# A change to a kernel

A Trainium2 kernel in raw Bass. Each change is traced through the code before it is run; then its result is given, and at the end why.

## The inputs

From the reference program:

~~~python
D_MODEL = 1024
BATCH = 1
SEQ = 512
DEPTH = 2
ATTN_WIDTH = D_MODEL // 2
RNN_WIDTH = D_MODEL - ATTN_WIDTH
DIFF_HEAD_DIM = 64
N_DIFF_HEADS = ATTN_WIDTH // (2 * DIFF_HEAD_DIM)
V_HEAD_DIM = 2 * DIFF_HEAD_DIM
ROT_DIM = DIFF_HEAD_DIM // 4
ROPE_THETA = 500000.0
LRU_BLOCK = 64
N_LRU_BLOCKS = RNN_WIDTH // LRU_BLOCK
CONV_WIDTH = 4
LRU_C = 8.0
D_FF = 4 * D_MODEL
PLE_DIM = 256
Q_BLOCK = 128
EPS = 1e-6
IN_WIDTH = 3 * ATTN_WIDTH + 2 * RNN_WIDTH
GRID_W = 64
CTX_LEN = 256
N_MIXERS = 3
F32 = jnp.float32
M_EXPAND = 2
M_DI = M_EXPAND * D_MODEL
M_HEADDIM = 64
M_NH = M_DI // M_HEADDIM
M_NG = 8
M_HPG = M_NH // M_NG
M_NS = 128
M_CONV_W = 5
M_CHUNK = 128
M_CONV_CH = M_DI + 2 * M_NG * M_NS
M_IN = M_DI + M_CONV_CH + 2 * M_NH
A_HEADDIM = 64
A_NH = D_MODEL // A_HEADDIM
A_NKV = 4
A_REP = A_NH // A_NKV
A_W = A_NH * A_HEADDIM
A_KW = A_NKV * A_HEADDIM
A_IN = 2 * A_W + 2 * A_KW
A_QBLOCK = 128
ROPE_BASE = 10000.0
S_DI = D_MODEL
S_GROUP = 16
S_NG = S_DI // S_GROUP
def setup_inputs(seed=0):
    out = dict(first_inputs(seed))
    for name, value in second_inputs(seed + 1).items():
        if name != "x":
            out[name + "_2"] = value
    return out
def setup_inputs(seed=0):
    import zlib
    import numpy as np
    out = dict(_drawn_inputs(seed))
    spreads = {}
    factors = {'lam_q': 4.287,
     'b_gate_a': 8.0,
     'b_gate_x': 8.0,
     'g_ple': 7.429,
     'ctx_2': 4.517,
     'norm_w_2': 6.307,
     'final_norm_w_2': 23.142,
     'm_conv_b_2': 7.127,
     'm_d_2': 200.0,
     'm_norm_w_2': 8.0,
     'a_q_norm_2': 8.0,
     'a_k_norm_2': 8.0}
    for name, (base, spread) in spreads.items():
        noise = np.random.default_rng([zlib.crc32(name.encode()), seed]).standard_normal(out[name].shape)
        drawn = base * np.exp(spread * noise) if base else spread * noise
        out[name] = jnp.asarray(drawn.astype(out[name].dtype))
    for name, factor in factors.items():
        out[name] = (out[name] * factor).astype(out[name].dtype)
    return out
~~~

## The kernel

This version passes the check below. Parts that the changes do not touch are left out, as marked.

~~~python
import math
from contextlib import ExitStack
import numpy as np
import concourse.bass as bass
from concourse import mybir
F32 = mybir.dt.float32
F32R = mybir.dt.float32r
BF16 = mybir.dt.bfloat16
I32 = mybir.dt.int32
ALU = mybir.AluOpType
ACT = mybir.ActivationFunctionType
AX = mybir.AxisListType
P = 128
DEPTH = 2
D = 1024
KB = D // P
S = 512
TILE = 2048
TM = 256
# ... lines 20 to 32 left out
CTX = 256
T = CTX + S
HALF = T // 2
GROUPS, HPG, HD, NS = 8, 4, 64, 128
MDI = GROUPS * HPG * HD
CHUNK = 128
NC = T // CHUNK
CTX_CHUNKS = CTX // CHUNK
TAPS, CW = 5, T + 2
KVH, REP = 4, 4
QH = KVH * REP
T_LAYERS = DEPTH * LAYER_TILES
# ... lines 45 to 50 stand in the diff
TWO_PI_1, TWO_PI_2 = 6.28125, 0.0019350051879882812
TWO_PI_3 = 2 * math.pi - TWO_PI_1 - TWO_PI_2
MAGIC = 12582912.0
def sbuf_map(nc, top):
    base = 16 * 1024 + 128
    def at(name, kib, shape, dt=F32):
        return nc.alloc_sbuf_tensor_at(name, shape, dt, offset=base + int(kib * 1024))
    return at
class Chain:
    def __init__(self, eng, sem, base=0):
        self.eng, self.sem, self.base, self.n = eng, sem, base, 0
    def __call__(self, ins):
        self.n += 1
        ins.then_inc(self.sem, 1)
        self.eng.wait_ge(self.sem, self.base + self.n)
def build(nc, io, stage=2):
    NT = io["wstream"].shape[0]
    at = sbuf_map(nc, None)
    wraw = at("wraw", 0, [P, 2, TILE])
    whi = at("whi", 16, [P, 2, TILE], F32R)
    wlo = at("wlo", 32, [P, 2, TILE], F32R)
# ... lines 72 to 89 left out
    ident = at("ident", 202, [P, P])
# ... lines 91 to 99 left out
    misc = at("misc", 206.75, [P, 16])
# ... lines 101 to 123 left out
    inhi = at("inhi", 48, [P, KB, T], F32R)
    inlo = at("inlo", 72, [P, KB, T], F32R)
# ... lines 126 to 141 left out
    xte = at("xte", 147.375, [P, NC, 2, HPG, HD])
    wdec = at("wdec", 184.375, [P, HPG, P])
    offs = at("offs", 186.375, [P, 2, HPG, HD])
    stmp = at("stmp", 188.375, [P, HPG, HD])
    acc = at("acc", 189.375, [P, T])
    rs2 = at("rs2", 186.375, [P, T])
    tab = at("tab", 192.375, [P, 10 * NC, 32])
# ... lines 149 to 156 left out
    tabg = at("tabg", 205.5, [P, 10 * NC, HPG])
    cpg = at("cpg", 206.4375, [P, 24])
    mng = at("mng", 206.5625, [P, 2])
    dtw = [at(f"dtw{i}", 174 + 1.5 * i, [P, NC, 64]) for i in range(8)]
# ... lines 161 to 167 stand in the diff
    cosT = at("cosT", 190, [P, S])
    sinT = at("sinT", 192, [P, S])
    rt2 = at("rt2", 194, [P, 2, S])
    bones = at("bones", 198, [P, P])
# ... lines 172 to 190 stand in the diff
    hfin = at("hfin", 120, [P, KB, S])
    hspill = nc.dram_tensor("hspill", (P, KB, T), F32, kind="Internal").ap() if stage > 1 else None
    ps = nc.alloc_psum_tensor("ps", [P, 8, 512], F32)
    TWO = lambda s: ps[:, 2 * s:2 * s + 2, :]
    def sem(name):
        return nc.alloc_semaphore(name)
    wfree, wsplit, tile_done, pool_go, wraw_read = (sem(n) for n in (
        "wfree", "wsplit", "tile_done", "pool_go", "wraw_read"))
    wland = [sem(f"wland{i}") for i in range(2)]
    cst = sem("cst_loaded")
    init_a, init_d = sem("init_a"), sem("init_d")
    layer_go = sem("layer_go")
    lw = [sem(f"layer_weights{i}") for i in range(2)]
# ... lines 204 to 208 left out
    Ls = {n: sem("L_" + n) for n in LN}
    lo_num, hi_num = Ls[LN[0]].num, Ls[LN[-1]].num
    assert hi_num - lo_num == len(LN) - 1
    out_s = sem("out_stored")
    ld2, ldc, spill, ld3, ldm = sem("params2_loaded"), sem("ctx_loaded"), sem("residual_dma"), sem("att_tables"), sem("d_loaded")
    a2, d2 = sem("act_step2"), sem("dve_step2")
    n_sq, n_ss, n_rt, n_rs, n_x = sem("norm_squares"), sem("norm_sums"), sem("norm_root"), sem("norm_rstd"), sem("norm_x")
    in_v = sem("in_scaled")
    in_t, in_hi, in_lo = sem("in_normed"), sem("in_hi"), sem("in_lo")
    dt_p, dt_a, dt_d = sem("dt_pe"), sem("dt_act"), sem("dt_dve")
    blk_ps = sem("block_sums")
    z_t, z_rd, x_rd, o_rd = sem("z_tanh"), sem("z_read"), sem("conv_in_read"), sem("out_read")
    cv_c, cv_t, cv_r, pads = sem("conv_done"), sem("conv_tanh"), sem("conv_silu"), sem("pads_zero")
    pre_ps, tok_r, ck_r, tabg_r = sem("tokens_turned"), sem("tokens_held"), sem("C_held"), sem("group_tables")
    xte_r, st_ps, sc_r, scan_r = sem("x_to_end"), sem("chunk_states"), sem("states_held"), sem("states_scanned")
    la_ps, ex_r, off_ps, offs_r = sem("log_decay"), sem("decay"), sem("off_sums"), sem("off_held")
    W_r, y_ps, y_rd = sem("weights_ready"), sem("y_sums"), sem("y_read")
    uh_r, u_r, sqz_r, acc_r2 = sem("u_hi"), sem("u_ready"), sem("y_squares"), sem("y_squares_added")
# ... lines 227 to 238 stand in the diff
    PREV_B = [SLOT_B[1], None, SLOT_B[3], SLOT_B[4], SLOT_B[5], SLOT_B[0]]
    CREDIT = 2
    def first_tile(l):
        return l * LAYER_TILES
# ... lines 243 to 246 left out
    def _(sp):
        for dst, name in ((h, "x"), (cvec, "cvec"), (lpall, "lparams")):
            sp.dma_start(dst[:, :, :], io[name]).then_inc(cst, 16)
        for dst, a, b in ((ident, 0, 128), (rperm, 128, 256), (misc, 256, 272), (maskf, 272, 400)):
# ... lines 251 to 267 left out
    def _(pool):
        pool.sem_inc(wfree, CREDIT)
        with pool.Fori(0, NT // 2) as i:
            for s in range(2):
                pool.wait_ge(wland[s], i * 16 + 16)
                pool.wait_ge(tile_done, i * 2 + (s + 1))
# ... lines 274 to 277 left out
                for n in range(PIECES):
                    c = slice(n * (TILE // PIECES), (n + 1) * (TILE // PIECES))
                    pool.wait_ge(wraw_read, i * 2 * PIECES + (s * PIECES + n + 1))
                    ins = pool.tensor_tensor(wlo[:, s, c], wraw[:, s, c], whi[:, s, c].bitcast(F32), ALU.subtract)
# ... lines 282 to 289 left out
    def _(pe):
# ... lines 291 to 371 left out
            def rope(m):
                n = rope_n[0]
                rope_n[0] += 1
                pe.wait_ge(L["rope_rd"], n - 1) if n >= 2 else pe.wait_ge(L["gate_t"], 8)
                pe.wait_ge(L["proj_r"], m // 2 + 1)
                pe.matmul(ps[:, 6 + n % 2, :], rperm[:, :], proj[:, m, :], start=True, stop=True
                          ).then_inc(L["rope_ps"], 1)
# ... lines 379 to 390 left out
            def scores(n):
                hd, qb = units[n]
                p, w = n % 2, (qb + 1) * P
                if n < 2:
                    pe.wait_ge(L["v_r"], 2 * n + 2)
                else:
                    pe.wait_ge(L["exp_r"], 2 * (n - 1))
                pe.wait_ge(L["rope_r"], 8)
                for c in range(2):
                    q = proj[64 * c:64 * c + 64, Q0 + hd, qb * P:(qb + 1) * P]
                    pe.matmul(ps[:, 2 * p + c, 0:w], q, proj[64 * c:64 * c + 64, K0 + hd, 0:w], start=True, stop=False)
                    mm = pe.matmul(ps[:, 2 * p + c, qb * P:w], identb[:, :], maskb[:, :], start=False, stop=True)
                mm.then_inc(L["qk_r"], 1)
# ... lines 404 to 486 left out
        def done_wait(k):
            pe.wait_ge(tile_done, k + (1 + CREDIT))
# ... lines 489 to 501 left out
        def dense(s, off, width, src, kbs, last, q, read, kwait=None, parts=(0, 1)):
            hi, lo = src
            if read:
                read()
            N = 3 * len(kbs)
            for group_of in ([parts] if len(parts) == 2 else [[x] for x in parts]):
                n = 0
                for i, kb in enumerate(kbs):
                    if kwait:
                        kwait(kb)
                    c = off(i)
                    for a, b in ((whi, hi), (wlo, hi), (whi, lo)):
                        for half in group_of:
                            mm = pe.matmul(ps[0:width, q + half, 0:HALF], a[:, s, c:c + width],
                                           b[:, kb, half * HALF:(half + 1) * HALF], start=(n == 0), stop=(n == N - 1))
                        n += 1
            if 1 in parts:
                mm.then_inc(tile_done if last else blk_ps, 1)
        IN, U = (inhi, inlo), (uh, ul)
        EIGHT = range(KB)
        def wait_split(k):
            pe.wait_ge(wsplit, k + 1)
# ... lines 524 to 544 left out
        def group(g, last):
# ... lines 546 to 627 left out
            dense(T_G0 % 2, lambda i: i * TM + P, P, IN, EIGHT, True, 2, lambda: pe.wait_ge(z_rd, g * 2 + 1))
# ... lines 629 to 640 left out
            for j in range(KB):
                if j >= 2:
                    read = lambda: pe.wait_ge(o_rd, g * 8 + (8 + j - 1))
                elif last:
# ... lines 645 to 647 left out
                dense((T_G0 + k) % 2, lambda i: i * D + j * P, P, U, range(2), j == KB - 1, 2 - 2 * (j % 2), read)
# ... lines 649 to 652 left out
        pe.wait_ge(y_rd, 6 * GROUPS + 6)
        for half in range(2):
            mm = pe.matmul(ps[:, 6 + half, 0:HALF], ones[:, :], acc[:, half * HALF:(half + 1) * HALF],
                           start=True, stop=True)
# ... lines 657 to 669 stand in the diff
            read()
            q = 2 * (unit % 2)
            order = [(m, kb) for kb in EIGHT for m in range(2)]
            if not kwait:
                order.sort(key=lambda x: x[0])
            for m, kb in order:
                if kwait and m == 0:
                    kwait(kb)
                c = kb * TM + m * P
                for i, (a, b) in enumerate(((whi, hi), (wlo, hi), (whi, lo))):
                    mm = pe.matmul(ps[:, q + m, :], a[:, k % 2, c:c + P], b[:, kb, t0:t0 + S],
# ... lines 681 to 783 stand in the diff
        L = Ls
        A = act.activation
        act.wait_ge(cst, CST)
        A(small[:, 0:16], cvec[:, :, :].rearrange("p a b -> p (a b)"), ACT.Tanh, scale=0.5).then_inc(init_a, 1)
# ... lines 788 to 791 left out
        A(ropeC[:, :], ropeC[:, :], ACT.Sin, scale=-1.0, bias=misc[:, 2:3]).then_inc(init_a, 1)
        act.wait_ge(init_d, INIT_D)
        with act.Fori(0, DEPTH) as l:
            st = Chain(act, L["a_step"])
            def tile_wait(k):
                act.wait_ge(tile_done, l * LAYER_TILES + (k + 1 + CREDIT))
# ... lines 798 to 801 left out
            A(small[:, 8:12], small[:, 4:8], ACT.Exp, scale=-1.0).then_inc(L["lsa"], 1)
            def rounded(j, g):
                for b in (2 * j, 2 * j + 1):
                    A(uhi[:, b, :], h[:, b, :], ACT.Copy, scale=lp[:, g + b:g + b + 1]).then_inc(L["uhi_r"], 1)
            def squared(n, j, tmp):
# ... lines 807 to 810 left out
                A((tmp if j else acc2)[:, :, :], h[:, 2 * j:2 * j + 2, :], ACT.Square).then_inc(L["sq_r"], 1)
# ... lines 812 to 815 left out
            def norm_root(n):
# ... lines 817 to 819 left out
                A(rstd[:, :], ps[:, 4, :], ACT.Sqrt, scale=1.0 / D, bias=misc[:, 0:1]).then_inc(L["sqrt_r"], 1)
# ... lines 821 to 845 left out
            for n in range(8):
                act.wait_ge(L["gate_ps"], n + 1)
                A((ga if n < 4 else gi)[:, n % 4, :], ps[:, 6 + n % 2, :], ACT.Tanh, scale=0.5,
                  bias=small[:, 16 + n:17 + n]).then_inc(L["gate_t"], 1)
# ... lines 850 to 862 left out
            def exps(n):
# ... lines 864 to 867 left out
                for c in range(2):
                    A(pexp[:, p, c, 0:w], ps[:, 2 * p + c, 0:w], ACT.Exp, bias=small[:, 44 + 2 * p + c:45 + 2 * p + c],
                      accum_out=small[:, 48 + 2 * p + c:49 + 2 * p + c]).then_inc(L["exp_r"], 1)
            def head_out(hd):
# ... lines 872 to 925 left out
        def done_wait(k):
            act.wait_ge(tile_done, k + (1 + CREDIT))
        def halves(x):
            return x.rearrange("p (a n) -> p a n", a=2)
        for dst, src in ((p2[:, :], io["params2"]), (triF[:, :], io["consts2"][:, 0:128]),
                         (triB[:, :], io["consts2"][:, 128:256]),
                         (masktmp[:, :, :].rearrange("p a b -> p (a b)"), io["consts2"][:, 256:512]),
                         (drow[:, :], io["m_d"].partition_broadcast(P)),
                         (arow[:, :], io["m_a_log"].partition_broadcast(P))):
# ... lines 935 to 999 left out
        def group(g, last):
            kt = g * G_TILES + T_G0
            blk0 = g * 10 + 2
# ... lines 1003 to 1018 left out
            for c in range(NC):
                act.wait_ge(st_ps, g * 6 + (c + 1))
                q = 4 + (c + 2) % 4
                for slots, d in ((SLOT_F, 0), (SLOT_B, 1)):
                    if c in slots:
                        ins = A(ast[:, slots[c], :], ps[:, q, d * 256:(d + 1) * 256], ACT.Copy)
                ins.then_inc(sc_r, 1)
            def decays(c):
# ... lines 1027 to 1029 left out
                for d in range(2):
                    for r in range(HPG):
                        ins = A(ebuf[:, d, r, :], ps[:, 4 + d, r * P:(r + 1) * P], ACT.Exp,
                                bias=tabg[:, K_NB + 2 * c + d, r:r + 1])
                ins.then_inc(ex_r, 1)
            def u_hi(half):
                act.wait_ge(y_rd, g * 6 + (6 + 3 * half + 3))
                for m in range(2):
                    ins = A(uh[:, m, half * HALF:(half + 1) * HALF], zs[:, m, half * HALF:(half + 1) * HALF],
# ... lines 1039 to 1056 left out
            act.wait_ge(tile_done, kt + CREDIT)
            u_hi(0)
            u_hi(1)
            A(sqz[:, :, :], zs[:, :, :], ACT.Square).then_inc(sqz_r, 1)
# ... lines 1061 to 1070 left out
        root(3, halves(rs2[:, :]), both, 1.0 / MDI)
        act.wait_ge(n_rt, 3)
        for dst, src in ((bones, io["consts2"][:, 512:640]), (perm2, io["consts2"][:, 640:768]),
                         (cosT, io["axial"][0]), (sinT, io["axial"][1])):
            act.dma_start(dst[:, :], src).then_inc(ld3, 16)
        for j in range(4):
            act.wait_ge(n_x, KB + 2 * j + 2)
            A(sq4[:, 2 * j:2 * j + 2, :], oacc[:, 2 * j:2 * j + 2, :], ACT.Square).then_inc(n_sq, 1)
# ... lines 1079 to 1178 stand in the diff
            A(sqb[:, 2 * n:2 * n + 2, 0:S], oacc[:, 2 * n:2 * n + 2, CTX:T], ACT.Square).then_inc(n_sq, 1)
        root(5, rs5[:, :], ps[:, 6, :], 1.0 / D)
    @block.vector
    def _(dve):
        L = Ls
        V = dve
        st = Chain(dve, init_d)
        st(V.memset(ones[:, :], 1.0))
        dve.wait_ge(cst, CST)
        st(V.tensor_copy(identb[:, :], ident[:, :]))
        st(V.tensor_copy(maskb[:, :], maskf[:, :]))
        st(V.tensor_copy(angt[0][:, :], posi[:, :]))
        st(V.tensor_scalar(angt[0][:, :], angt[0][:, :], misc[:, 1:2], None, ALU.mult))
        st(V.tensor_scalar(angt[1][:, :], angt[0][:, :], 1.0 / (2 * math.pi), MAGIC, ALU.mult, ALU.add))
        st(V.tensor_scalar(angt[1][:, :], angt[1][:, :], MAGIC, None, ALU.subtract))
        for part in (TWO_PI_1, TWO_PI_2, TWO_PI_3):
            st(V.scalar_tensor_tensor(out=angt[0][:, :], in0=angt[1][:, :], scalar=-part, in1=angt[0][:, :],
# ... lines 1196 to 1200 left out
        st(V.scalar_tensor_tensor(out=cv, in0=small[:, 0:16], scalar=1.0, in1=cv, op0=ALU.add, op1=ALU.mult))
# ... lines 1202 to 1206 left out
        with dve.Fori(0, DEPTH) as l:
            st = Chain(dve, L["d_step"])
            def tile_wait(k):
                dve.wait_ge(tile_done, l * LAYER_TILES + (k + 1 + CREDIT))
# ... lines 1211 to 1252 left out
            def conv(b):
# ... lines 1254 to 1256 left out
                for i in (1, 2, 3):
                    ins = V.scalar_tensor_tensor(out=xc[:, b, i:], in0=x[:, 0:S - i], scalar=tap(3 - i),
# ... lines 1259 to 1305 left out
            def rope(m, scale):
                n = rope_n[0]
                rope_n[0] += 1
                dve.wait_ge(L["rope_ps"], n + 1)
                V.scalar_tensor_tensor(out=rtmp[:, n % 2, :], in0=ps[:, 6 + n % 2, :], scalar=scale, in1=ropeS[:, :],
                                       op0=ALU.mult, op1=ALU.mult).then_inc(L["rope_rd"], 1)
                st(V.scalar_tensor_tensor(out=proj[:, m, :], in0=proj[:, m, :], scalar=scale, in1=ropeC[:, :],
                                          op0=ALU.mult, op1=ALU.mult))
                dve.wait_ge(L["rope_rd"], n + 1)
                V.tensor_tensor(proj[:, m, :], proj[:, m, :], rtmp[:, n % 2, :], ALU.add).then_inc(L["rope_r"], 1)
# ... lines 1316 to 1403 left out
        def done_wait(k):
            dve.wait_ge(tile_done, k + (1 + CREDIT))
        def halves(x):
            return x.rearrange("p (a n) -> p a n", a=2)
        st = Chain(dve, d2)
# ... lines 1409 to 1459 left out
        dt(V.scalar_tensor_tensor(out=tab[:, K_G:K_G + 2 * NC, :].rearrange("p (c d) r -> p c (d r)", d=2),
                                  in0=dtw[2][:, :, :], scalar=-1.0, in1=arow[:, :].unsqueeze(1).broadcast_to([P, NC, 64]),
                                  op0=ALU.mult, op1=ALU.mult))
# ... lines 1463 to 1512 left out
        def group(g, last):
# ... lines 1514 to 1568 left out
            def u_lo(half):
                dve.wait_ge(uh_r, g * 2 + (half + 1))
                for m in range(2):
                    cols = slice(half * HALF, (half + 1) * HALF)
                    ins = V.scalar_tensor_tensor(out=ul[:, m, cols], in0=zs[:, m, cols], scalar=mng[:, m:m + 1],
# ... lines 1574 to 1609 left out
            def squares(m):
                dve.wait_ge(sqz_r, g + 1)
                ins = V.tensor_tensor(acc[:, :], acc[:, :], sqz[:, m, :], ALU.add)
# ... lines 1613 to 1653 left out
        for b in range(KB):
            st(V.tensor_tensor(oacc[:, b, :], oacc[:, b, :], rs2[:, :], ALU.mult))
            for t0, t1, c in SEG:
                ins = V.scalar_tensor_tensor(out=oacc[:, b, t0:t1], in0=oacc[:, b, t0:t1], scalar=modv[0][:, 16 + b, c:c + 1],
                                             in1=hback[:, b, t0:t1], op0=ALU.mult, op1=ALU.add)
            ins.then_inc(n_x, 1)
        dve.wait_ge(n_x, 2 * KB)
        norm_gain(1)
        recip(4, rs2[:, :])
        make_in(1, oacc)
        dve.wait_ge(rsh_r, 1)
        for m in range(2):
# ... lines 1666 to 1763 stand in the diff
            for m in range(2):
                b = 2 * j + m
                ins = V.scalar_tensor_tensor(out=oacc[:, b, CTX:T], in0=ps[:, 2 * (j % 2) + m, :],
                                             scalar=modv[1][:, 16 + b, 0:1], in1=oacc[:, b, CTX:T],
                                             op0=ALU.mult, op1=ALU.add)
            ins.then_inc(hf_r, 1)
        dve.wait_ge(hf_r, 4)
        recip(5, rs5[:, :])
        for b in range(KB):
            V.scalar_tensor_tensor(out=hfin[:, b, :], in0=oacc[:, b, CTX:T], scalar=p2[:, C2_FN + b:C2_FN + b + 1],
# ... lines 1774 to 1779 left out
def softplus(V, st, out, e, z, z2, p):
    st(V.tensor_scalar(z, e, 2.0, None, ALU.add))
    st(V.reciprocal(z, z))
# ... lines 1783 to 1786 left out
        st(V.scalar_tensor_tensor(out=p, in0=p, scalar=1.0 / n, in1=z2, op0=ALU.add, op1=ALU.mult))
    st(V.scalar_tensor_tensor(out=p, in0=p, scalar=1.0, in1=z, op0=ALU.add, op1=ALU.mult))
# ... lines 1789 to 1803 left out
    for half in (0, 64):
# ... lines 1805 to 1845 left out
def second_tiles(i):
    w, out = i["m_in_w_2"][0], cut_wide(i["m_out_w_2"][0])
    conv0 = MDI
    b0, c0, dt0 = 2 * MDI, 2 * MDI + GROUPS * NS, 2 * MDI + 2 * GROUPS * NS
# ... lines 1850 to 1894 left out
    half = 32
# ... lines 1896 to 1940 left out
~~~

## The check

Each version is built for the chip and then run in the instruction-level simulator with its race detector on. The run must end, and the outputs must be finite and agree with the reference within bounds. A version can fail by a data race, a semaphore race, a deadlock, NaN or inf, wrong values, a read of memory that it has not written, or a refusal by the build. The simulator fills memory that was never written with NaN and refuses most reads of bytes that still belong to an earlier tile.

## Change 1, to the kernel above

~~~diff
--- before.py
+++ after.py
@@ -45,6 +45,7 @@
 T_DT, T_XS0, T_BC0, T_G0 = (T_LAYERS + n for n in range(4))
 G_TILES = 4
 T_ATT = T_G0 + G_TILES * GROUPS - 2
+UNITS = QH * 4
 C2_GF, C2_NW, C2_MB, C2_FN, C2_CP, C2_MN, C2_DTB, C2_QN, C2_KN = 0, 8, 24, 72, 80, 272, 288, 289, 290
 NP2 = 291
 K_G, K_NB, K_EXLA, K_TE, K_DEC = (2 * NC * n for n in range(5))
@@ -161,7 +162,7 @@
     dtT = at("dtT", 171, [64, T])
     qb_ = at("qb", 120, [P, KB, S])
     kf = at("kf", 136, [P, 2, T])
-    vf = at("vf", 142, [P, 2, T])
+    vtok2 = at("vtok2", 142, [P, NC, 256])
     gs = at("gs", 148, [P, KB, S])
     qsq = at("qsq", 164, [P, KB, S])
     ksq = at("ksq", 180, [P, 2, T])
@@ -172,19 +173,16 @@
     perm2 = at("perm2", 198.5, [P, P])
     ohi = at("ohi", 48, [P, KB, S], F32R)
     olo = at("olo", 64, [P, KB, S], F32R)
-    vtok2 = at("vtok2", 80, [P, NC, 256])
-    vaug = at("vaug", 86, [P, NC, P])
-    kk = at("kk", 89, [64, T])
-    nmx = at("nmx", 92, [P, 2, 4, 2])
-    nm4 = at("nm4", 92.125, [P, 2, 4])
-    K1 = [at(f"K1{i}", 164 + 6 * i, [P, T], F32R) for i in range(2)]
-    K2 = [at(f"K2{i}", 167 + 6 * i, [P, T], F32R) for i in range(2)]
-    Q1 = [at(f"Q1{i}", (176, 180, 142)[i], [P, S], F32R) for i in range(3)]
-    Q2 = [at(f"Q2{i}", (178, 182, 144)[i], [P, S], F32R) for i in range(3)]
-    qq = at("qq", 146, [64, S])
-    K2z = [at(f"K2z{i}", (198, 92.5)[i], [P, T], F32R) for i in range(2)]
-    pT2 = at("pT2", 184, [P, NC, S])
-    osum = at("osum", 196, [P, S])
+    pexp2 = [at(f"pexp2{i}", 80 + 3 * i, [P, T]) for i in range(2)]
+    pTu = [at(f"pTu{i}", (86, 89, 92, 189)[i], [P, NC, P]) for i in range(4)]
+    nm = at("nm", 95, [P, 4])
+    rsum = at("rsum", 95.0625, [P, 16])
+    rrec = at("rrec", 95.125, [P, 2, 8])
+    Q1 = [[at(f"Q1{i}{n}", 164 + 6 * i + 2 * n, [P, S], F32R) for n in range(2)] for i in range(2)]
+    QL = [at(f"QL{i}", 168 + 6 * i, [P, S], F32R) for i in range(2)]
+    kk = at("kk", 176, [64, T])
+    K1 = [at(f"K1{i}", (180, 192)[i], [P, T], F32R) for i in range(2)]
+    K2 = [[at(f"K2{i}{n}", (183, 195)[i] + 3 * n, [P, T], F32R) for n in range(2)] for i in range(2)]
     hback = at("hback", 120, [P, KB, T])
     sq4 = at("sq4", 144, [P, KB, T])
     rs5 = at("rs5", 190, [P, S])
@@ -227,12 +225,12 @@
     a_rd, g_t, g_rd, ln_r, rsh_r = sem("kvq_read"), sem("g_tanh"), sem("g_read"), sem("head_log"), sem("head_rstd")
     qn_r, rp_ps, rp_rd, rp_r = sem("qk_normed"), sem("rope2_sums"), sem("rope2_read"), sem("rope2_done")
     ssh, vt_ps, vt_r = sem("head_sums"), sem("v_turned"), sem("v_held")
-    k_hi, k_lo, q_hi, q_lo, va_r = sem("k_hi"), sem("k_lo"), sem("q_hi"), sem("q_lo"), sem("v_of_head")
-    s_ps, mx_r, mx_ps, mxh_r, mxl_r = sem("scores"), sem("max_ready"), sem("max_row"), sem("max_hi"), sem("max_lo")
-    sT_ps, p_r2, o_ps, o_ev, oy2 = sem("scoresT"), sem("probs"), sem("head_out"), sem("head_out_read"), sem("o_gated")
+    k_hi, k_lo, q_hi, q_lo = sem("k_hi"), sem("k_lo"), sem("q_hi"), sem("q_lo")
+    s_ps, mx_r, rs_r, rs_ps = sem("scores"), sem("max_ready"), sem("sum_recips"), sem("sum_rows")
+    tA_ps, tB_ps, tA_r, tB_r = sem("probs_turned_a"), sem("probs_turned_b"), sem("probsT_a"), sem("probsT_b")
+    p_r2, o_ps, o_ev, oy2 = sem("probs"), sem("head_out"), sem("head_out_read"), sem("o_gated")
     oh_r, ol_r, hf_r, fin = sem("o_hi"), sem("o_lo"), sem("final_h"), sem("final_out")
     g_step, h_step = sem("group_step"), sem("heads_step")
-    mxf_r = sem("head_max_ready")
     SLOT_F = {0: 0, 1: 1, 2: 2, 3: 3, 4: 4}
     SLOT_B = {0: 5, 1: 6, 3: 7, 4: 8, 5: 9}
     PREV_F = [None, 0, 1, 2, 3, 4]
@@ -657,13 +655,21 @@
         mm.then_inc(n_ss, 1)
         norm_sums(4, 3, sq4, T)
         pe.wait_ge(o_rd, 8 * GROUPS + 8)
-        for m, k in ((0, 0), (1, 0), (0, 1), (1, 1)):
-            if m == 0:
-                wait_split(T_ATT + k)
-            u = 2 * k + m
-            dense((T_ATT + k) % 2, lambda i: i * TM + m * P, P, IN, EIGHT, m == 1, 2 * m,
-                  (lambda: pe.wait_ge(a_rd, u - 1)) if u >= 2 else None,
-                  (lambda kb: pe.wait_ge(in_lo, KB + kb + 1)) if u == 0 else None)
+        wait_split(T_ATT)
+        for m in range(2):
+            dense(T_ATT % 2, lambda i: i * TM + m * P, P, IN, EIGHT, m == 1, 2 * m, None,
+                  (lambda kb: pe.wait_ge(in_lo, KB + kb + 1)) if m == 0 else None)
+        pe.wait_ge(n_rt, 4)
+        wait_split(T_ATT + 1)
+        for c in range(NC):
+            if c >= 4:
+                pe.wait_ge(vt_r, c - 3)
+            cs = slice(c * P, (c + 1) * P)
+            for kb in EIGHT:
+                for i, (a, w) in enumerate(((inhi, whi), (inhi, wlo), (inlo, whi))):
+                    mm = pe.matmul(ps[:, 4 + c % 4, 0:TM], a[:, kb, cs], w[:, (T_ATT + 1) % 2, kb * TM:(kb + 1) * TM],
+                                   start=(kb == 0 and i == 0), stop=(kb == KB - 1 and i == 2))
+            mm.then_inc(vt_ps if c < NC - 1 else tile_done, 1)
         def lat_tile(k, unit, src, t0, read, kwait=None):
             hi, lo = src
             wait_split(k)
@@ -681,103 +687,116 @@
                                    start=(kb == 0 and i == 0), stop=(kb == KB - 1 and i == 2))
             mm.then_inc(tile_done, 1)
         def q_tile(j):
-            lat_tile(T_ATT + 2 + j, j, IN, CTX, lambda: pe.wait_ge(a_rd, 3 + j))
+            lat_tile(T_ATT + 2 + j, j, IN, CTX, lambda: pe.wait_ge(a_rd, j + 1))
+        def g_tile(j):
+            lat_tile(T_ATT + 6 + j, j, IN, CTX,
+                     lambda: pe.wait_ge(a_rd, 5 + j) if j < 2 else pe.wait_ge(g_rd, j - 1))
         def head_sums_q(b0):
-            pe.wait_ge(a_rd, 4 + b0 // 2 + 2)
-            pe.wait_ge(ln_r, 1 + b0 // 4)
+            pe.wait_ge(a_rd, 2 + b0 // 2 + 2)
+            pe.wait_ge(ln_r, 1) if b0 == 0 else pe.wait_ge(rp_rd, 4)
             for b in range(4):
                 mm = pe.matmul(ps[:, 4 + b, :], bones[:, :], qsq[:, b0 + b, :], start=True, stop=True)
             mm.then_inc(ssh, 1)
+        def rope_turn(n):
+            if n < 4:
+                pe.wait_ge(ln_r, 2)
+            elif n < 8:
+                pe.wait_ge(ln_r, 3)
+            else:
+                pe.wait_ge(rp_rd, n - 3)
+            pe.wait_ge(qn_r, 1 if n < 2 else 2 + (n - 2) // 4)
+            src = kf[:, n, CTX:T] if n < 2 else qb_[:, n - 2, :]
+            pe.matmul(ps[:, 4 + n % 4, :], perm2[:, :], src, start=True, stop=True).then_inc(rp_ps, 1)
         q_tile(0)
         q_tile(1)
+        q_tile(2)
         pe.wait_ge(ld3, 16 * 4)
         pe.wait_ge(a_rd, 2)
-        pe.wait_ge(n_rt, 4)
+        pe.wait_ge(vt_r, NC)
         for m in range(2):
             for half in range(2):
                 mm = pe.matmul(ps[:, 4 + 2 * m + half, 0:HALF], bones[:, :], ksq[:, m, half * HALF:(half + 1) * HALF],
                                start=True, stop=True)
         mm.then_inc(ssh, 1)
-        q_tile(2)
+        q_tile(3)
         head_sums_q(0)
-        q_tile(3)
+        g_tile(0)
+        for n in range(4):
+            rope_turn(n)
+        g_tile(1)
         head_sums_q(4)
-        for j in range(4):
-            lat_tile(T_ATT + 6 + j, j, IN, CTX,
-                     lambda: pe.wait_ge(a_rd, 7 + j) if j < 2 else pe.wait_ge(g_rd, j - 1))
-        pe.wait_ge(ln_r, 3)
-        for n in range(10):
-            pe.wait_ge(qn_r, 1 if n < 2 else 2 + (n - 2) // 4)
-            if n >= 4:
-                pe.wait_ge(rp_rd, n - 3)
-            src = kf[:, n, CTX:T] if n < 2 else qb_[:, n - 2, :]
-            pe.matmul(ps[:, 4 + n % 4, :], perm2[:, :], src, start=True, stop=True).then_inc(rp_ps, 1)
-        pe.wait_ge(g_rd, 4)
-        for c in range(NC):
-            if c >= 4:
-                pe.wait_ge(vt_r, c - 3)
-            for b in range(2):
-                mm = pe.transpose(ps[:, c % 4, b * P:(b + 1) * P], vf[:, b, c * P:(c + 1) * P], ident[:, :])
-            mm.then_inc(vt_ps, 1)
-        pe.wait_ge(vt_r, NC)
-        pe.wait_ge(rp_rd, 10)
-        def score_max(h, t):
-            j, p = h // REP % 2, h % 3
-            if t == 0:
-                if h % REP == 0:
-                    pe.wait_ge(k_lo, h // REP + 1)
-                pe.wait_ge(q_lo, h + 1)
-            q = 2 * (t % 2)
-            n = 4 * h + t
-            if n >= 2:
-                pe.wait_ge(mx_r, n - 1)
-            for half in range(2):
-                ks = slice(half * HALF, (half + 1) * HALF)
-                pe.matmul(ps[:, q + half, 0:HALF], Q1[p][:, t * P:(t + 1) * P], K1[j][:, ks],
-                          start=True, stop=False)
-                mm = pe.matmul(ps[:, q + half, 0:HALF], Q2[p][:, t * P:(t + 1) * P], K2z[j][:, ks],
-                               start=False, stop=True)
+        g_tile(2)
+        for n in range(4, 8):
+            rope_turn(n)
+        g_tile(3)
+        for n in range(8, 10):
+            rope_turn(n)
+        def scores(u):
+            b, t, e = u // 8, u // 2 % 4, u % 2
+            j, p = b // 2 % 2, b % 2
+            if u == 0:
+                pe.wait_ge(g_rd, 4)
+            if u % 8 == 0:
+                pe.wait_ge(q_lo, b + 1)
+                pe.wait_ge(k_lo, b // 2 + 1)
+            if u >= 2:
+                pe.wait_ge(p_r2, u - 1)
+            ts = slice(t * P, (t + 1) * P)
+            for q, k0, k1 in ((0, 0, S), (1, S, T)):
+                out = ps[:, 2 * e + q, 0:k1 - k0]
+                pe.matmul(out, Q1[p][e][:, ts], K1[j][:, k0:k1], start=True, stop=False)
+                mm = pe.matmul(out, QL[p][:, ts], K2[j][e][:, k0:k1], start=False, stop=True)
             mm.then_inc(s_ps, 1)
-        def max_row(h):
-            pe.wait_ge(mxf_r, h + 1)
-            if h:
-                pe.wait_ge(mxl_r, h)
+        def turn_probs(u):
+            pe.wait_ge(p_r2, u + 1)
+            if u == 0:
+                pe.wait_ge(rp_rd, 10)
+            else:
+                pe.wait_ge(tA_r, u)
+            for kb in range(4):
+                mm = pe.transpose(ps[:, 4, kb * P:(kb + 1) * P], pexp2[u % 2][:, kb * P:(kb + 1) * P], ident[:, :])
+            mm.then_inc(tA_ps, 1)
+            if u:
+                pe.wait_ge(tB_r, u)
+            for kb in range(4, NC):
+                mm = pe.transpose(ps[:, 5, (kb - 4) * P:(kb - 3) * P], pexp2[u % 2][:, kb * P:(kb + 1) * P], ident[:, :])
+            mm.then_inc(tB_ps, 1)
+        def attend(u):
+            b, t, j = u // 8, u // 2 % 4, u // 16
+            pe.wait_ge(tA_r, u + 1)
+            pe.wait_ge(tB_r, u + 1)
+            if t == 0 and b:
+                pe.wait_ge(o_ev, b)
+            for kb in range(NC):
+                for e in range(2):
+                    mm = pe.matmul(ps[64 * e:64 * e + 64, 6, t * P:(t + 1) * P], vtok2[:, kb, HD * j:HD * j + HD],
+                                   pTu[(u - 1 + e) % 4][:, kb, :], start=(kb == 0), stop=(kb == NC - 1))
+            mm.then_inc(o_ps, 1)
+        def sum_rows(b):
+            pe.wait_ge(rs_r, b + 1)
+            if b:
+                pe.wait_ge(oy2, b)
             for t in range(4):
-                mm = pe.matmul(ps[:, 4, t * P:(t + 1) * P], nm4[:, h % 2, t:t + 1].broadcast_to([P, P]), ident[:, :],
-                               start=True, stop=True)
-            mm.then_inc(mx_ps, 1)
-        def attend(h):
-            j, p = h // REP, h % 3
-            pe.wait_ge(mxl_r, h + 1)
-            def pv(kb):
-                pe.wait_ge(p_r2, 6 * h + kb + 1)
-                if kb == 0:
-                    pe.wait_ge(va_r, j + 1)
-                    if h:
-                        pe.wait_ge(o_ev, h)
-                return pe.matmul(ps[:, 7, :], vaug[:, kb, :], pT2[:, kb, :], start=(kb == 0), stop=(kb == NC - 1))
-            for kb in range(NC):
-                n = 6 * h + kb
-                if n >= 2:
-                    pe.wait_ge(p_r2, n - 1)
-                pe.matmul(ps[:, 5 + kb % 2, :], K1[j % 2][:, kb * P:(kb + 1) * P], Q1[p][:, :], start=True, stop=False)
-                pe.matmul(ps[:, 5 + kb % 2, :], K2[j % 2][:, kb * P:(kb + 1) * P], Q2[p][:, :], start=False, stop=True
-                          ).then_inc(sT_ps, 1)
-                if h + 1 < QH and kb < 4:
-                    score_max(h + 1, kb)
-                if kb == NC - 1 and h + 1 < QH:
-                    max_row(h + 1)
-                if kb:
-                    pv(kb - 1)
-            pv(NC - 1).then_inc(o_ps, 1)
-        for t in range(4):
-            score_max(0, t)
-        max_row(0)
-        for h in range(QH):
-            attend(h)
+                for e in range(2):
+                    n = 2 * t + e
+                    mm = pe.matmul(ps[64 * e:64 * e + 64, 7, t * P:(t + 1) * P],
+                                   rrec[:, b % 2, n:n + 1].broadcast_to([P, HD]), ident[:, :], start=True, stop=True)
+            mm.then_inc(rs_ps, 1)
+        scores(0)
+        scores(1)
+        for u in range(UNITS):
+            turn_probs(u)
+            if u + 2 < UNITS:
+                scores(u + 2)
+            if u % 2 == 0 and u:
+                attend(u - 1)
+            if u % 8 == 1 and u > 8:
+                sum_rows(u // 8 - 1)
+        attend(UNITS - 1)
+        sum_rows(QH // 2 - 1)
         for j in range(4):
             lat_tile(T_ATT + 10 + j, j, (ohi, olo), 0, (lambda: pe.wait_ge(hf_r, j - 1)) if j >= 2 else (
-                lambda: pe.wait_ge(mx_r, 64)), (lambda kb: pe.wait_ge(ol_r, kb + 1)) if j == 0 else None)
+                lambda: pe.wait_ge(p_r2, UNITS)), (lambda kb: pe.wait_ge(ol_r, kb + 1)) if j == 0 else None)
         norm_sums(5, 4, sqb, S)
     @block.scalar
     def _(act):
@@ -1079,100 +1098,101 @@
         root(4, halves(rs2[:, :]), both, 1.0 / D)
         make_in(1)
         blk0 = 2 + 10 * (GROUPS - 1) + 8
-        for n in range(4):
-            k, m = n // 2, n % 2
-            act.wait_ge(blk_ps, blk0 + k + 1) if m == 0 else done_wait(T_ATT + k)
+        for m in range(2):
+            act.wait_ge(blk_ps, blk0 + 1) if m == 0 else done_wait(T_ATT)
             src = ps[:, 2 * m:2 * m + 2, 0:HALF]
-            ins = A(halves((vf if k else kf)[:, m, :]), src, ACT.Copy)
-            if k == 0:
-                ins = A(halves(ksq[:, m, :]), src, ACT.Square)
-            ins.then_inc(a_rd, 1)
+            A(halves(kf[:, m, :]), src, ACT.Copy)
+            A(halves(ksq[:, m, :]), src, ACT.Square).then_inc(a_rd, 1)
+        for c in range(NC):
+            act.wait_ge(vt_ps, c + 1) if c < NC - 1 else done_wait(T_ATT + 1)
+            A(vtok2[:, c, :], ps[:, 4 + c % 4, 0:TM], ACT.Copy).then_inc(vt_r, 1)
         def q_tile(j):
             done_wait(T_ATT + 2 + j)
             A(qb_[:, 2 * j:2 * j + 2, :], TWO(j % 2), ACT.Copy)
             A(qsq[:, 2 * j:2 * j + 2, :], TWO(j % 2), ACT.Square).then_inc(a_rd, 1)
+        def g_tanh(j):
+            done_wait(T_ATT + 6 + j)
+            A(gs[:, 2 * j:2 * j + 2, :], TWO(j % 2), ACT.Tanh, scale=0.5).then_inc(g_t, 1)
+        def q_log(n):
+            act.wait_ge(ssh, 2 + n)
+            A(qsq[:, 4 * n:4 * n + 4, :], ps[:, 4:8, :], ACT.Ln, scale=1.0 / HD, bias=misc[:, 0:1]).then_inc(ln_r, 1)
+            act.wait_ge(ln_r, 2 + n)
+        def q_root(n):
+            A(qsq[:, 4 * n:4 * n + 4, :], qsq[:, 4 * n:4 * n + 4, :], ACT.Exp, scale=-0.5).then_inc(rsh_r, 1)
+        def split_q(b, part):
+            if part == 0:
+                act.wait_ge(rp_r, b + 3)
+                if b >= 2:
+                    act.wait_ge(s_ps, 8 * b - 8)
+            e, half = part // 2, part % 2
+            ins = A(Q1[b % 2][e][64 * half:64 * half + 64, :], qb_[64 * e:64 * e + 64, b, :], ACT.Copy)
+            if part == 3:
+                ins.then_inc(q_hi, 1)
+        def split_k(j, part):
+            src = kf[64 * (j % 2):64 * (j % 2) + 64, j // 2, :]
+            if part == 0:
+                act.wait_ge(rp_r, j // 2 + 1)
+                if j:
+                    act.wait_ge(k_lo, j)
+                if j >= 2:
+                    act.wait_ge(s_ps, 16 * j - 16)
+                A(kk[:, :], src, ACT.Copy)
+            elif part == 1:
+                A(K1[j % 2][0:64, :], src, ACT.Copy)
+            elif part == 2:
+                A(K2[j % 2][0][0:64, :], src, ACT.Copy)
+            else:
+                A(K2[j % 2][1][64:128, :], src, ACT.Copy).then_inc(k_hi, 1)
         q_tile(0)
         q_tile(1)
+        q_tile(2)
         act.wait_ge(ssh, 1)
         k4 = ksq[:, :, :].rearrange("p m (a n) -> p (m a) n", a=2)
         A(k4, ps[:, 4:8, 0:HALF], ACT.Ln, scale=1.0 / HD, bias=misc[:, 0:1]).then_inc(ln_r, 1)
-        q_tile(2)
         q_tile(3)
-        for n in range(2):
-            act.wait_ge(ssh, 2 + n)
-            A(qsq[:, 4 * n:4 * n + 4, :], ps[:, 4:8, :], ACT.Ln, scale=1.0 / HD, bias=misc[:, 0:1]).then_inc(ln_r, 1)
-        act.wait_ge(ln_r, 3)
+        q_log(0)
         A(ksq[:, :, :], ksq[:, :, :], ACT.Exp, scale=-0.5).then_inc(rsh_r, 1)
-        for n in range(2):
-            A(qsq[:, 4 * n:4 * n + 4, :], qsq[:, 4 * n:4 * n + 4, :], ACT.Exp, scale=-0.5).then_inc(rsh_r, 1)
-        for j in range(4):
-            done_wait(T_ATT + 6 + j)
-            A(gs[:, 2 * j:2 * j + 2, :], TWO(j % 2), ACT.Tanh, scale=0.5).then_inc(g_t, 1)
-        for c in range(NC):
-            act.wait_ge(vt_ps, c + 1)
-            A(vtok2[:, c, :], ps[:, c % 4, 0:256], ACT.Copy).then_inc(vt_r, 1)
-        act.wait_ge(rp_r, 10)
-        act.wait_ge(vt_r, NC)
-        def split_q(hq, part):
-            r0 = 64 * (hq % 2)
-            src = qb_[r0:r0 + 64, hq // 2, :]
-            if part == 0:
-                if hq:
-                    act.wait_ge(q_lo, hq)
-                if hq > 2:
-                    act.wait_ge(o_ps, hq - 2)
-                A(qq[:, :], src, ACT.Copy)
-            elif part == 1:
-                A(Q1[hq % 3][0:64, :], src, ACT.Copy)
-            else:
-                A(Q1[hq % 3][64:128, :], src, ACT.Copy).then_inc(q_hi, 1)
-        def max_hi(hq):
-            act.wait_ge(mx_ps, hq + 1)
-            A(Q2[hq % 3][64:128, :], ps[64:128, 4, :], ACT.Copy).then_inc(mxh_r, 1)
-        def ones_and_v(j):
-            if j:
-                act.wait_ge(o_ps, 4 * j)
-            A(vaug[:, :, 0:64], vtok2[:, :, 64 * j:64 * j + 64], ACT.Copy).then_inc(va_r, 1)
+        q_root(0)
+        g_tanh(0)
+        g_tanh(1)
+        q_log(1)
+        q_root(1)
+        g_tanh(2)
+        act.wait_ge(qn_r, 3)
+        for part in range(4):
+            split_q(0, part)
+        for part in range(4):
+            split_k(0, part)
+        g_tanh(3)
+        def probs(u):
+            p = u % 2
+            act.wait_ge(mx_r, u + 1)
+            if u >= 2:
+                act.wait_ge(tB_ps, u - 1)
+            n = u // 8 % 2 * 8 + u % 8
+            A(pexp2[p][:, :], ps[:, 2 * p:2 * p + 2, :].rearrange("p a n -> p (a n)")[:, 0:T], ACT.Exp,
+              bias=nm[:, u % 4:u % 4 + 1], accum_out=rsum[:, n:n + 1]).then_inc(p_r2, 1)
         def o_hi(b):
             act.wait_ge(oy2, b + 1)
             A(ohi[:, b, :], qb_[:, b, :], ACT.Copy).then_inc(oh_r, 1)
-        def split_k(j):
-            src = kf[64 * (j % 2):64 * (j % 2) + 64, j // 2, :]
-            if j:
-                act.wait_ge(k_lo, j)
-            if j >= 2:
-                act.wait_ge(o_ps, 4 * (j - 1))
-            A(kk[:, :], src, ACT.Copy)
-            A(K1[j % 2][0:64, :], src, ACT.Copy)
-            A(K2[j % 2][0:64, :], src, ACT.Copy)
-            A(K2z[j % 2][0:64, :], src, ACT.Copy).then_inc(k_hi, 1)
-        for part in range(3):
-            split_q(0, part)
-        split_k(0)
-        ones_and_v(0)
-        for part in range(3):
-            split_q(1, part)
-        max_hi(0)
-        for hq in range(QH):
-            if hq:
-                act.wait_ge(o_ps, hq)
-            for kb in range(NC):
-                act.wait_ge(sT_ps, 6 * hq + kb + 1)
-                A(pT2[:, kb, :], ps[:, 5 + kb % 2, :], ACT.Exp).then_inc(p_r2, 1)
-                if kb < 3 and hq + 2 < QH:
-                    split_q(hq + 2, kb)
-            if hq + 1 < QH:
-                max_hi(hq + 1)
-            if hq % REP == 1 and hq // REP + 1 < KVH:
-                split_k(hq // REP + 1)
-            if hq % 2 == 0 and hq:
-                o_hi(hq // 2 - 1)
-            act.wait_ge(o_ps, hq + 1)
-            r0 = 64 * (hq % 2)
-            A(qb_[r0:r0 + 64, hq // 2, :], ps[0:64, 7, :], ACT.Copy)
-            A(osum[r0:r0 + 64, :], ps[64:128, 7, :], ACT.Copy).then_inc(o_ev, 1)
-            if hq % REP == REP - 1 and hq // REP + 1 < KVH:
-                ones_and_v(hq // REP + 1)
+        probs(0)
+        probs(1)
+        for u in range(UNITS):
+            b, i = u // 8, u % 8
+            act.wait_ge(tA_ps, u + 1)
+            if u >= 4:
+                act.wait_ge(o_ps, u // 2 - 1)
+            if u == 3:
+                act.wait_ge(rp_r, 10)
+            A(pTu[u % 4][:, 0:4, :], ps[:, 4, :].rearrange("p (k n) -> p k n", k=4), ACT.Copy).then_inc(tA_r, 1)
+            if u + 2 < UNITS:
+                probs(u + 2)
+            if i < 4 and b + 1 < QH // 2:
+                split_q(b + 1, i)
+            if i >= 4 and b % 2 == 0 and b // 2 + 1 < KVH:
+                split_k(b // 2 + 1, i - 4)
+            if i == 4 and b:
+                o_hi(b - 1)
         o_hi(QH // 2 - 1)
         for n in range(4):
             act.wait_ge(hf_r, n + 1)
@@ -1666,98 +1686,115 @@
             ins = V.scalar_tensor_tensor(out=kf[:, m, :], in0=kf[:, m, :], scalar=p2[:, C2_KN:C2_KN + 1],
                                          in1=ksq[:, m, :], op0=ALU.mult, op1=ALU.mult)
         ins.then_inc(qn_r, 1)
-        for n in range(2):
+        st(V.memset(K2[0][0][64:128, :].bitcast(F32), 0.0))
+        st(V.memset(K2[0][1][0:64, :].bitcast(F32), 0.0))
+        def q_norm(n):
             dve.wait_ge(rsh_r, 2 + n)
             V.scalar_tensor_tensor(out=qb_[:, 4 * n:4 * n + 4, :], in0=qb_[:, 4 * n:4 * n + 4, :],
                                    scalar=p2[:, C2_QN:C2_QN + 1], in1=qsq[:, 4 * n:4 * n + 4, :],
                                    op0=ALU.mult, op1=ALU.mult).then_inc(qn_r, 1)
-        dve.wait_ge(qn_r, 3)
-        for x in K2:
-            st(V.memset(x[64:128, :].bitcast(F32), 0.0))
-            st(V.memset(x[64:65, :].bitcast(F32), 1.0))
-            st(V.memset(x[96:97, :].bitcast(F32), 1.0))
-        for j in range(4):
+        def gate(j):
             dve.wait_ge(g_t, j + 1)
             x = gs[:, 2 * j:2 * j + 2, :]
             V.scalar_tensor_tensor(out=x, in0=x, scalar=1.0, in1=TWO(j % 2), op0=ALU.add, op1=ALU.mult
                                    ).then_inc(g_rd, 1)
-        for n in range(10):
-            x, f = (kf[:, n, CTX:T], 1.0) if n < 2 else (qb_[:, n - 2, :], HD ** -0.5)
+        def rope_of(n):
+            return (kf[:, n, CTX:T], 1.0) if n < 2 else (qb_[:, n - 2, :], HD ** -0.5)
+        def rope_sin(n):
             dve.wait_ge(rp_ps, n + 1)
-            V.scalar_tensor_tensor(out=rt2[:, n % 2, :], in0=ps[:, 4 + n % 4, :], scalar=f, in1=sinT[:, :],
+            if n >= 2:
+                dve.wait_ge(rp_r, n - 1)
+            V.scalar_tensor_tensor(out=rt2[:, n % 2, :], in0=ps[:, 4 + n % 4, :], scalar=rope_of(n)[1], in1=sinT[:, :],
                                    op0=ALU.mult, op1=ALU.mult).then_inc(rp_rd, 1)
+        def rope_add(n):
+            x, f = rope_of(n)
             st(V.scalar_tensor_tensor(out=x, in0=x, scalar=f, in1=cosT[:, :], op0=ALU.mult, op1=ALU.mult))
             dve.wait_ge(rp_rd, n + 1)
             V.tensor_tensor(x, x, rt2[:, n % 2, :], ALU.add).then_inc(rp_r, 1)
-            if n >= 1:
-                dve.wait_ge(rp_r, n)
-        dve.wait_ge(rp_r, 10)
-        dve.wait_ge(vt_r, NC)
-        st(V.memset(vaug[:, :, 64:128], 1.0))
-        for x in Q2:
-            st(V.memset(x[64:128, :].bitcast(F32), 0.0))
-        for x in K2z:
-            st(V.memset(x[64:128, :].bitcast(F32), 0.0))
+        def rope(n):
+            rope_sin(n)
+            rope_add(n)
         k = Chain(dve, h_step)
         def k_split(j):
             dve.wait_ge(k_hi, j + 1)
             V.tensor_tensor(K1[j % 2][64:128, :], kk[:, :], K1[j % 2][0:64, :].bitcast(F32), ALU.subtract
                             ).then_inc(k_lo, 1)
-        def q_split(hq):
-            p = hq % 3
-            dve.wait_ge(q_hi, hq + 1)
-            V.tensor_tensor(Q2[p][0:64, :], qq[:, :], Q1[p][0:64, :].bitcast(F32), ALU.subtract).then_inc(q_lo, 1)
-        def sum_recip(b, t):
-            dve.wait_ge(o_ev, 2 * b + 2)
-            k(V.reciprocal(osum[:, t * P:(t + 1) * P], osum[:, t * P:(t + 1) * P]))
-        def maxima(hq, b=None):
-            p = hq % 2
-            if hq > 1:
-                dve.wait_ge(mx_ps, hq - 1)
-            for t in range(4):
-                dve.wait_ge(s_ps, 4 * hq + t + 1)
-                q = 2 * (t % 2)
-                V.tensor_reduce(nmx[:, p, t, :], ps[:, q:q + 2, 0:HALF], AX.X, ALU.max).then_inc(mx_r, 1)
-                if b is not None and t < 3:
-                    sum_recip(b, t)
-            dve.wait_ge(mx_r, 4 * hq + 4)
-            V.tensor_reduce(nm4[:, p, :], nmx[:, p, :, :], AX.X, ALU.max, negate=True).then_inc(mxf_r, 1)
-            dve.wait_ge(mxf_r, hq + 1)
+        def q_split(b):
+            p = b % 2
+            dve.wait_ge(q_hi, b + 1)
+            for e in range(2):
+                r = slice(64 * e, 64 * e + 64)
+                ins = V.tensor_tensor(QL[p][r, :], qb_[r, b, :], Q1[p][e][r, :].bitcast(F32), ALU.subtract)
+            ins.then_inc(q_lo, 1)
+        q_norm(0)
+        rope(0)
+        rope(1)
+        gate(0)
+        rope(2)
+        rope(3)
+        gate(1)
+        q_norm(1)
+        rope(4)
+        rope(5)
+        gate(2)
+        rope(6)
+        rope(7)
+        q_split(0)
+        k_split(0)
+        gate(3)
+        rope_sin(8)
+        rope_sin(9)
+        def maximum(u):
+            p = u % 2
+            dve.wait_ge(s_ps, u + 1)
+            V.tensor_reduce(nm[:, u % 4:u % 4 + 1], ps[:, 2 * p:2 * p + 2, :].rearrange("p a n -> p (a n)")[:, 0:T],
+                            AX.X, ALU.max, negate=True).then_inc(mx_r, 1)
+        def recips(b):
+            dve.wait_ge(p_r2, 8 * b + 8)
+            n = b % 2 * 8
+            V.reciprocal(rrec[:, b % 2, :], rsum[:, n:n + 8]).then_inc(rs_r, 1)
         def gated(b):
-            x, g = qb_[:, b, :], gs[:, b, :]
-            k(V.tensor_tensor(x, x, osum[:, :], ALU.mult))
-            V.scalar_tensor_tensor(out=x, in0=x, scalar=0.5, in1=g, op0=ALU.mult, op1=ALU.mult).then_inc(oy2, 1)
+            dve.wait_ge(o_ps, 4 * b + 4)
+            V.scalar_tensor_tensor(out=qb_[:, b, :], in0=ps[:, 6, :], scalar=0.5, in1=gs[:, b, :],
+                                   op0=ALU.mult, op1=ALU.mult).then_inc(o_ev, 1)
+        def normed(b):
+            dve.wait_ge(rs_ps, b + 1)
+            dve.wait_ge(o_ev, b + 1)
+            V.tensor_tensor(qb_[:, b, :], qb_[:, b, :], ps[:, 7, :], ALU.mult).then_inc(oy2, 1)
         def o_lo(b):
             dve.wait_ge(oh_r, b + 1)
             V.tensor_tensor(olo[:, b, :], qb_[:, b, :], ohi[:, b, :].bitcast(F32), ALU.subtract).then_inc(ol_r, 1)
-        def max_lo(hq):
-            p = hq % 3
-            dve.wait_ge(mxh_r, hq + 1)
-            V.tensor_tensor(Q2[p][96:128, :], ps[96:128, 4, :], Q2[p][96:128, :].bitcast(F32), ALU.subtract
-                            ).then_inc(mxl_r, 1)
-        q_split(0)
-        k_split(0)
-        q_split(1)
-        maxima(0)
-        max_lo(0)
-        for hq in range(QH):
-            pair = hq // 2 - 1 if hq % 2 == 0 and hq else None
-            if hq + 1 < QH:
-                maxima(hq + 1, pair)
-            if hq + 2 < QH:
-                q_split(hq + 2)
-            if hq + 1 < QH:
-                max_lo(hq + 1)
-            if hq % REP == 1 and hq // REP + 1 < KVH:
-                k_split(hq // REP + 1)
-            if pair is not None:
-                sum_recip(pair, 3)
-                gated(pair)
-            if hq % 2 == 1 and hq > 1:
-                o_lo(hq // 2 - 1)
-        for t in range(4):
-            sum_recip(QH // 2 - 1, t)
+        maximum(0)
+        rope_add(8)
+        maximum(1)
+        rope_add(9)
+        dve.wait_ge(rp_r, 10)
+        for u in range(UNITS):
+            b, i = u // 8, u % 8
+            dve.wait_ge(tB_ps, u + 1)
+            if u >= 4:
+                dve.wait_ge(o_ps, u // 2 - 1)
+            V.tensor_copy(pTu[u % 4][:, 4:NC, :], ps[:, 5, 0:2 * P].rearrange("p (k n) -> p k n", k=2)).then_inc(tB_r, 1)
+            if u + 2 < UNITS:
+                maximum(u + 2)
+            if b and i == 0:
+                recips(b - 1)
+            if b and i == 1:
+                gated(b - 1)
+            if b and i == 2:
+                normed(b - 1)
+            if u == 3:
+                k(V.memset(K2[1][0][64:128, :].bitcast(F32), 0.0))
+                k(V.memset(K2[1][1][0:64, :].bitcast(F32), 0.0))
+            if i == 3 and b % 2 == 1 and b // 2 + 1 < KVH:
+                k_split(b // 2 + 1)
+            if i == 4 and b + 1 < QH // 2:
+                q_split(b + 1)
+            if b and i == 6:
+                o_lo(b - 1)
+        recips(QH // 2 - 1)
         gated(QH // 2 - 1)
+        normed(QH // 2 - 1)
         o_lo(QH // 2 - 1)
         for j in range(4):
             done_wait(T_ATT + 10 + j)
~~~

### Trace

1. The hunks in order.
 - Constants: `UNITS = 64`.
 - Map: `vtok2` takes 142-148. New `pexp2` 80-86, `pTu` 86-95 and 189-192, `nm`/`rsum`/`rrec` at 95, `Q1`/`QL` 164-176, `kk` 176-179, `K1` 180-183 and 192-195, `K2` 183-189 and 195-201.
 - Semaphores: maximum-row ones out; `rs_r`, `rs_ps`, `tA_*`, `tB_*` in.
 - PE: V computed token-major in banks 4-7, ropes interleaved with gate tiles, scores in banks 0-3, transposes in 4 and 5, heads in 6, reciprocal rows in 7.
 - ACT and DVE: matching splits, exponentials, copies, reciprocals and gating.

2. K and V tiles. K fills banks 0-1 (m=0, `blk_ps`) and 2-3 (m=1, `tile_done`); ACT waits `blk0 + 1`, then `done_wait(T_ATT)`. V waits `n_rt` 4, then c=0..3 use banks 4..7. c=4 waits `vt_r` 1 and c=5 waits 2, each the previous reader of that bank. The last chunk increments only `tile_done`, which is what ACT awaits for c=5. Output is [128 tokens, 256]; the weights lie at columns `kb*TM`, the same packing as before. `vtok2` overlies `hback` and `sq4`; `n_rt` 4 follows the sums that read `sq4`, and the residual adds precede the norm. The K and V places are ordered.

3. Q and gate tiles. `a_rd` counts 2 for K, then 3,4,5,6 for Q. q_tile(0) waits 1, q_tile(3) waits 4, g_tile(0) waits 5, g_tile(1) waits 6. Those are the readers two units back. g_tile(2),(3) wait `g_rd` 1 and 2. K head sums wait `vt_r` 6 before banks 4-7; `head_sums_q(0)` waits `a_rd` 4 and `ln_r` 1; `head_sums_q(4)` waits `a_rd` 6 and `rp_rd` 4.

4. Can the interleaving lock up? DVE: q_norm(0) needs `rsh_r` 2, from ACT after q_log(0). Rope 0,1 need turns issued after g_tile(0). gate(0) needs g_tanh(0). Rope 2,3 bring `rp_rd` to 4, which releases head_sums_q(4), q_log(1) and q_root(1). g_tile(2) needs only `g_rd` 1. Turns 4-7 need `ln_r` 3 and `qn_r` 3 at most. gate(2) needs g_tanh(2), before ACT's `qn_r` 3 wait. q_split(0) needs `q_hi` 1, which needs `rp_r` 3. Turns 8 and 9 wait `rp_rd` 5 and 6. Every wait has an earlier producer.

5. Is `rt2` or the rotated data reused early? rope_sin(n) waits `rp_r` n-1, so the add of n-2 is finished. Sines 8 and 9 take slots 0 and 1, and their adds follow. `qn_r` reaches DVE's in-place update through PE's `rp_ps`.

6. Overlays on the square buffers. DVE memsets `K2[0][0][64:128]` at 183-186, the bytes of `ksq[:, 1, :]`, directly after the instruction that reads them, with no `qn_r` wait. Is that a race? It is a write after a read on one engine. The Trainium skill's PSUM page states a strict FIFO queue, and its VectorE page a start only once the pipe empties unless unheld; both operands start at different quadrants. Its warning concerns reads of fresh writes, which this is not: reads of the older op are consumed before the younger op's elements. No other engine still reads `ksq`, since PE finished at `ssh` 1 and ACT at `rsh_r` 1. This is the least explicit ordering in the change. `K2[0][1]` covers dead `rs2`. ACT's `Q1[0]`, `kk` and `K1[0]` come after `qn_r` 3, the last DVE read of `qsq` and `ksq`.

7. Late overlays. `pTu3` covers `cosT`: ACT waits `rp_r` 10 at u=3, DVE before its loop. `K1[1]`, `K2[1]` cover `sinT`, `rt2`, `bones`, `perm2`; the memsets are at u=3 and ACT's parts at u=4..7, all after rope 10. `K2[1][1]` ends at 201, below `ident` at 202. `pexp2`, `pTu`, `nm` cover `inlo`: first writes follow `done_wait(T_ATT + 9)` or `g_rd` 4.

8. Score algebra. `Q1[p][e]` has rounded q in both halves against K high and K low. `QL` rows 64e pair with K high in `K2[j][e]` rows 64e; the other rows of `K2` are zeroed and never rewritten. KV head is b//2 in scores and u//16 in `attend`, which agree. 512+256 columns fill exactly the 768 read flat.

9. Ring counts. scores(u) waits `p_r2` u-1, releasing banks of u-2. probs(u) waits `tB_ps` u-1, the turns of u-2. `nm` has four slots, and scores(u) implies probs(u-2). Copies to `pTu[u%4]` wait `o_ps` u//2-1: u=4 needs 1, u=63 needs 30, the pair 58,59. attend(1) runs at PE u=2, so u=4 is reached. turn(0) waits `rp_rd` 10; later turns wait `tA_r`, `tB_r` u.

10. Q and K refills. ACT split_q(2,0) at u=8 waits `s_ps` 8, so `Q1[0]` is free. q_split(1) at u=4 precedes scores(8) at PE u=6. split_k(2,0) at u=20 waits `s_ps` 16; k_split(2) at u=27 precedes scores(32) at u=30. split_k(3) waits 32, for units 16-31.

11. Output. The two halves of bank 6 lie in different quadrants, so the interleaved groups do not clear each other's bits by the skill's PSUM page; groups of later t use other columns and the earlier sums are complete. attend(9) waits `o_ev` 1, from gated(0) at DVE u=9 after `o_ps` 4 (attend(7), PE u=8). sum_rows(0) at u=9 needs recips(0) at DVE u=8; normed(0) at u=10 waits `rs_ps` 1. sum_rows(7) waits `rs_r` 8 and `oy2` 7. Column n=2t+e matches `rsum`. The product with `ident` lays reciprocals along tokens, and 0.5 with tanh+1 is kept.

12. Tail: output tiles wait `p_r2` 64 for banks 0-3 and `ol_r` per block. Operand legality: fp32 transposes use fp32 `ident`, and every float32r tile is written as such or zeroed. No failure follows from the printed lines. The riskiest access is the memset over `ksq[:, 1, :]`, closed by DVE's in-order execution of `ins.then_inc(qn_r, 1)` before `st(V.memset(K2[0][0]...))`. The forecast is a pass, with a race report there as the main doubt.

Verdict before the run: it passes the check (chance of passing: 82 in 100).

### Result

The version failed with a data race.

~~~text
RaceCondition: Single-core race (core 0)
WRITE(K200_188) without proper synchronization with prior op READ(ksq_162) which is DVE instruction #1523, but this WRITE is only synchronized with DVE instructions through #1521.
Prior Instruction I-10883 : DVE TensorScalarPtr out=[dt.float32@kf_158_set+768:[[1536, 128], [1, 768]]] in=[dt.float32@kf_158_set+768:[[1536, 128], [1, 768]], dt.float32@p2_144_set+290:[[291, 128], [1, 1]], dt.float32@ksq_162_set+768:[[1536, 128], [1, 768]]] op0=AluOpType.mult reverse0=False op1=AluOpType.mult reverse1=False apply_transpose=False is_tensor_scalar_addr=False is_scalar_tensor_tensor=True is_tensor_tensor_scan=False negate_second_output=False  update:S[qk_normed]++1
Current Instruction I-10884 : DVE Memset out=[dt.float32@K200_188_set+49152:[[768, 64], [1, 768]]] mode=Const constant=0  update:S[dve_step2]++1
~~~

## Trying a fix

Step 6 found this place but closed it by execution order. The message's prior read of ksq_162 at +768 is DVE #1523, qk_normed is `qn_r`, and K200_188 is `K2[0][0]`. Its write is covered only through #1521, so DVE needs an explicit wait for `qn_r` 1.

~~~diff
--- before.py
+++ after.py
@@ -1687,4 +1687,5 @@
                                          in1=ksq[:, m, :], op0=ALU.mult, op1=ALU.mult)
         ins.then_inc(qn_r, 1)
+        dve.wait_ge(qn_r, 1)
         st(V.memset(K2[0][0][64:128, :].bitcast(F32), 0.0))
         st(V.memset(K2[0][1][0:64, :].bitcast(F32), 0.0))
~~~

The second `kf` normalisation increments `qn_r`, so a wait for 1 orders its read of `ksq[:, 1, :]` before the memset. That increment already stands ahead of the wait, and the later two come after it on DVE, so neither a deadlock nor a count race arises. The other printed DVE overlays are ordered by `q_hi`, `k_hi` or `rp_r`. A second race in the long unit loop, hidden until now, is the remaining doubt. Chance of passing: 85 in 100.

The patched version passed the check.

The pass confirms that the reported order is supplied and that no second fault stops the check; the patched version was not run on a chip. The wait cures the fault and keeps the change whole. The forecast's "The other printed DVE overlays are ordered by `q_hi`, `k_hi` or `rp_r`" is too wide: `K2[0][1]` is zeroed over `rs2` before DVE waits for any of those three in this stretch, and `nm` over `inlo` follows `s_ps`. The body of `make_in`, called just before, is among the left-out lines.

## Why change 1 failed

The deciding rule, which the message applies: between two Vector compute instructions, a write after a read needs a wait that covers the read's completion, or an explicit drain, and queue order does not count. In the passing kernel `dve.wait_ge(qn_r, 3)` stood before the `K2` memsets, and `K2` lay over `qsq`.

On a chip (not run) this pair is likely safe. By the Trainium skill's VectorE page, a held instruction starts only when every earlier Vector instruction has finished. The memset's output starts in quadrant 2 and the previous one's in quadrant 0, so it is held. The page calls this a model, and there it is more lenient than the checker.

The trace in hindsight. Step 6 found the exact pair and named it rightly as a write after a read on one engine, but closed it wrongly. It took FIFO order and the pipe drain as sufficient for a check that runs a race detector, after noting "with no `qn_r` wait" itself. The printed code hinted at the checker's demand: `Chain` waits after every instruction, and the removed `dve.wait_ge(qn_r, 3)` stood directly before the old memsets. The change drops that wait while moving `K2[0][0]` onto `ksq`.

The held rule that step 6 leans on speaks of the chip, not of the detector. Step 12 repeated the closure as "DVE's in-order execution", and its "No failure follows from the printed lines" is false: the read, the memset and the missing wait are all printed. It did name the place as the main doubt, yet the verdict gave 82. The ring counts in steps 9 and 10 hold, and the patched version showed no second fault.

To carry over. When a change moves a buffer onto bytes that an earlier instruction of the same engine reads, look for a wait, direct or through another engine, that covers the read's completion before the new write; Vector queue order does not satisfy the race detector.
